# A change to a kernel

A Trainium2 kernel in Tile. Each change is traced through the code before it is run; then its result is given, and at the end why.

## The inputs

From the reference program:

~~~python
D_MODEL = 1024
BATCH = 1
SEQ = 256
DEPTH = 1
N_META = 16
HEAD_DIM = 64
ATTN_HEADS = (D_MODEL // 2) // HEAD_DIM
KV_HEADS = 2
GQA_GROUP = ATTN_HEADS // KV_HEADS
ATTN_WIDTH = ATTN_HEADS * HEAD_DIM
KV_WIDTH = KV_HEADS * HEAD_DIM
LRU_WIDTH = D_MODEL // 2
LRU_BLOCKS = 8
LRU_BLOCK = LRU_WIDTH // LRU_BLOCKS
LRU_C = 8.0
CONV_WIDTH = 4
WINDOW = 128
BLOCK = 128
PAD = BLOCK - N_META
MIX_WIDTH = ATTN_WIDTH + LRU_WIDTH
IN_WIDTH = ATTN_WIDTH + 2 * KV_WIDTH + 2 * LRU_WIDTH
D_FF = 4 * D_MODEL
EPS = 1e-6
NEG = -1e30
HEAD_DIM_2 = 128
N_HEADS_MOBA = 8
N_HEADS_GDN = 8
MOBA_WIDTH = N_HEADS_MOBA * HEAD_DIM_2
GDN_WIDTH = N_HEADS_GDN * HEAD_DIM_2
MOBA_BLOCK = 256
MOBA_TOPK = 3
MOBA_Q_CHUNK = 32
GDN_CHUNK = 64
ROPE_THETA = 10000.0
D_FF_2 = -(-8 * D_MODEL // (3 * 256)) * 256
PLE_DIM = 256
IN_SIZES = (MOBA_WIDTH, MOBA_WIDTH, MOBA_WIDTH, 3 * GDN_WIDTH, GDN_WIDTH,
            N_HEADS_GDN, N_HEADS_GDN, D_MODEL, D_MODEL)
IN_WIDTH_2 = int(sum(IN_SIZES))
def setup_inputs(seed=0):
    out = dict(first_inputs(seed))
    for name, value in second_inputs(seed + 1).items():
        if name != "x":
            out[name + "_2"] = value
    return out
def setup_inputs(seed=0):
    import zlib
    import numpy as np
    out = dict(_drawn_inputs(seed))
    spreads = {}
    factors = {'b_a': 30.738, 'b_x': 8.0, 'attn_sinks': 8.0}
    for name, (base, spread) in spreads.items():
        noise = np.random.default_rng([zlib.crc32(name.encode()), seed]).standard_normal(out[name].shape)
        drawn = base * np.exp(spread * noise) if base else spread * noise
        out[name] = __import__('jax').numpy.asarray(drawn.astype(out[name].dtype))
    for name, factor in factors.items():
        out[name] = (out[name] * factor).astype(out[name].dtype)
    return out
~~~

## The kernel

This version passes the check below. Parts that the changes do not touch are left out, as marked.

~~~python
from contextlib import ExitStack
import numpy as np
import concourse.bass as bass
from concourse import mybir
from concourse._compat import with_exitstack
F32 = mybir.dt.float32
F32R = mybir.dt.float32r
BF16 = mybir.dt.bfloat16
AF = mybir.ActivationFunctionType
ALU = mybir.AluOpType
AX = mybir.AxisListType
PSUM = bass.MemoryType.PSUM
P = 128
D = 1024
KD = D // P
T = 256
NM = 16
GW = 544
TM = T + NM
EPS = 1e-6
NEG = -1e30
NW, NR, NG, TAIL = 9, 3, 38, 5
HOP, AHEAD, SLACK, LEAD, URGENT = 0.2, 1.2, 0.0, 1.4, 2
ADD, SUB, MUL, MAX = ALU.add, ALU.subtract, ALU.mult, ALU.max
CST = {}
_off = 0
for _n, _w in (("mask_a", 144), ("mask_b", 256), ("mask_c", 256), ("mle", 128), ("mgt", 128),
               ("lvl", 3 * 128), ("nsl", 128), ("bd", 128), ("eye", 16), ("tri", 128), ("cos", 256), ("sin", 256)):
    CST[_n] = (_off, _w)
    _off += _w
NCST = _off
VEC = {}
_off = 0
for _n, _w in (("conv_w", 16), ("conv_b", 4), ("b_a", 4), ("b_x", 4), ("lam", 4), ("conv2", 96), ("gdn", 1)):
    VEC[_n] = (_off, _w)
    _off += _w
NVEC = _off
ROWS = {"g_pre_mix": 0, "g_post_mix": 1, "g_pre_ffn": 2, "g_post_ffn": 3, "ln_pre_mix": 4,
        "ln_post_mix": 5, "ln_pre_ffn": 6, "ln_post_ffn": 7, "ln_ple": 8}
WARM = 5
ORDER = "0 1 ga 2 3 pa z gb"
SAME = dict(act=0.1, dve=0.12, pool=0.1, pe=0.0, dma=0.0)
class Clock:
    def __init__(self):
        self.now = dict.fromkeys(("act", "dve", "pool", "pe", "dma"), 0.0)
        self.done, self.read, self.by = {}, {}, {}
        self.bank, self.user = {}, {}
    def of(self, *tiles):
        return max((self.done.get(t.tensor.name, 0.0) for t in tiles), default=0.0)
    def step(self, eng, cost, outs, ins):
        t = self.now[eng]
        for n in ins:
            t = max(t, self.done.get(n, 0.0) + (HOP if self.by.get(n) != eng else SAME[eng]))
            if n in self.bank:
                t = max(t, self.bank[n] if self.user.get(n) != eng else 0.0)
        for n in outs:
            if n in self.bank:
                t = max(t, self.read.get(n, 0.0), self.done.get(n, 0.0) if self.by.get(n) != eng else 0.0)
        end = t + cost
        self.now[eng] = end - 2.0 if eng == "dma" else end
        for n in ins:
            self.read[n] = max(self.read.get(n, 0.0), end)
            if n in self.bank:
                self.bank[n], self.user[n] = end, eng
        for n in outs:
            self.done[n], self.by[n] = end, eng
class Soon(tuple):
    pass
class Timed:
    def __init__(self, clock, eng, name):
        self.clock, self.eng, self.name = clock, eng, name
    def __getattr__(self, op):
        call = getattr(self.eng, op)
        def f(*args, **kw):
            r = call(*args, **kw)
            aps = [(k, x) for k, x in list(enumerate(args)) + list(kw.items()) if hasattr(x, "tensor")]
            outs = [x.tensor.name for k, x in aps if k in (0, "out", "accum_out")]
            ins = [x.tensor.name for k, x in aps if k not in (0, "out", "accum_out")]
            o = args[0] if args else kw["out"]
            n = o.free_size()
            if "dma" in op:
                self.clock.step("dma", 2.0 + 3.1e-6 * n * o.partition_size() * 4, outs, ins)
                return r
            if self.name == "pe":
                if op == "transpose":
                    cost = 0.11
                elif kw["rhs"].dtype == F32R:
                    cost = max(0.104, 0.422e-3 * n)
                else:
                    cost = max(0.207, 1.69e-3 * n)
            elif self.name == "act":
                cost = 0.06 + 0.833e-3 * n + (0.093 if "accum_out" in kw else 0.0)
            elif self.name == "dve":
                m = max(x.free_size() for k, x in aps)
                cost = 0.07 + 1.04e-3 * m + (0.06 if op == "scalar_tensor_tensor" else 0.0)
            else:
                cost = 0.46 if kw.get("op") == ALU.pow else 0.09 + 2.1e-3 * n
            self.clock.step(self.name, cost, outs, ins)
            return r
        return f
@with_exitstack
def griffin_then_moba_gdn_kernel(ctx: ExitStack, tc, a, out):
    nc = tc.nc
    clk = Clock()
    act, dve, pool, pe, dma = (Timed(clk, e, n) for e, n in (
        (nc.scalar, "act"), (nc.vector, "dve"), (nc.gpsimd, "pool"), (nc.tensor, "pe"), (nc.sync, "dma")))
    cp = ctx.enter_context(tc.tile_pool(name="cp", bufs=1))
    wp = ctx.enter_context(tc.tile_pool(name="wp", bufs=NW))
    hp = ctx.enter_context(tc.tile_pool(name="hp", bufs=1))
    pp = ctx.enter_context(tc.tile_pool(name="pp", bufs=8, space=PSUM))
    dp = ctx.enter_context(tc.tile_pool(name="dp", bufs=1, space=bass.MemoryType.DRAM))
    ctx.enter_context(tc.manual_schedule())
    def pt():
        t = pp.tile([P, 512], F32, tag="ps", name="ps")
        clk.bank[t.tensor.name] = 0.0
        return t
    def gt(n=512, dt=F32, nm="g"):
        return hp.tile([P, GW], dt, tag="g", name=nm, bufs=NG)[:, :n]
    def gr(nm="gr"):
        return [gt(dt=F32R, nm=nm) for _ in range(2)]
    def small(nm, shape, bufs=1):
        return hp.tile(list(shape), F32, tag=nm, name=nm, bufs=bufs)
    def a3(ap, n):
        return ap.rearrange("p (a b) -> p a b", a=n)
    def bc4(ap, n=4):
        return ap.unsqueeze(1).to_broadcast([P, n, ap.shape[1]])
    def bcr(ap, n, w=P):
        return ap.unsqueeze(2).to_broadcast([P, n, w])
    def blk(j):
        return slice(j * P, (j + 1) * P)
    def sub(tiles, k):
        if k // 2 >= len(tiles) or tiles[k // 2] is None:
            return None
        return [x[:, (k % 2) * T:(k % 2 + 1) * T] for x in tiles[k // 2]]
    def mm(o, l, r, start=True, stop=True):
        pe.matmul(o, lhsT=l, rhs=r, start=start, stop=stop)
    def mm3(o, l, r, start, stop):
        mm(o, l[0], r[0], start, False)
        mm(o, l[0], r[1], False, False)
        mm(o, l[1], r[0], False, stop)
    def hilo(src, hi, lo, eng=None):
        act.activation(hi, src, AF.Copy)
        (eng or dve).tensor_tensor(lo, src, hi.bitcast(F32), op=SUB)
    def tr4(src):
        ps = pt()
        for j in range(4):
            pe.transpose(ps[:, blk(j)], src[:, blk(j)], ident)
        return ps
    ident = cp.tile([P, P], F32, name="ident")
    cst = cp.tile([P, NCST], F32, name="cst")
    vec = cp.tile([P, NVEC], F32, name="vec")
    bcv = cp.tile([P, 24], F32, name="bcv")
    mhalf = cp.tile([P, 8], F32, name="mhalf")
    ones = cp.tile([P, 1], F32, name="ones")
    def C(n, i=0, w=None):
        o, full = CST[n]
        return cst[:, o + i:o + i + (full if w is None else w)]
    def V(n, i, w=1):
        o, _ = VEC[n]
        return vec[:, o + i:o + i + w]
    jobs, posts, sides = [], [], []
    END = object()
    pos = dict(dma=0, prep=0, base=0, use=0, free=0)
    flat, raws, wts, half, extras, lows = [], {}, {}, [], {}, []
    def job(srcs, fn):
        jobs.append((srcs, fn))
    def weight_dma():
        i = pos["dma"]
        if i < len(flat):
            raws[i] = wp.tile([P, D], F32, tag="raw", name="raw", bufs=NR)
            clk.now["dma"] = max([clk.now["dma"]] + lows[i - NR:i - NR + 1] * (i >= NR))
            dma.dma_start(raws[i], flat[i])
            pos["dma"] += 1
            if i in extras:
                extras[i]()
    def low_eng(i):
        return pool if i < 2 else dve
    def prep():
        i = pos["prep"]
        if not half:
            assert i < pos["free"] + NW
            while pos["dma"] <= i:
                weight_dma()
            half[:] = [wp.tile([P, D], F32R, tag=n, name=n) for n in ("whi", "wlo")]
            hilo(*[x[:, 0:512] for x in [raws[i]] + half], low_eng(i))
            return
        hilo(*[x[:, 512:D] for x in [raws.pop(i)] + half], low_eng(i))
        lows.append(clk.of(half[1]))
        wts[i] = tuple(half)
        half.clear()
        pos["prep"] += 1
        while pos["dma"] < min(len(flat), pos["prep"] + NR):
            weight_dma()
    def arrival():
        return clk.of(raws[pos["prep"]]) if pos["prep"] in raws else 1e9
    def prefetch():
        while pos["prep"] < min(len(flat), pos["free"] + NW) and (
                pos["prep"] < pos["use"] + URGENT or
                max(clk.now["act"], clk.now["dve"], arrival()) < clk.now["pe"] + AHEAD):
            prep()
    def weight(j):
        i = pos["base"] + j
        pos["use"] = max(pos["use"], i + 1)
        while pos["prep"] <= i:
            prep()
        return wts[i]
    def free(j):
        pos["free"] = pos["base"] + j
        for i in [i for i in wts if i < pos["free"]]:
            del wts[i]
    def advance(s):
        y = next(s[1], END)
        if y is END:
            sides.remove(s)
        else:
            s[0] = () if y is None else y if isinstance(y, (tuple, list)) else (y,)
        return y is not END and y is not None
    def side(g, first=False):
        s = [(), g]
        sides.insert(0 if first else len(sides), s)
        advance(s)
    def tick(weights=True):
        for fn in posts[:]:
            posts.remove(fn)
            fn()
        for s in sides[:]:
            while s in sides and clk.of(*s[0]) + HOP <= clk.now["pe"] + (LEAD if isinstance(s[0], Soon) else SLACK):
                if not advance(s):
                    break
        if weights:
            prefetch()
    def idle():
        for fn in posts[:]:
            posts.remove(fn)
            fn()
        ts = [clk.of(*s[0]) + HOP for s in sides]
        if ts:
            i = ts.index(min(ts))
            clk.now["pe"] = max(clk.now["pe"], ts[i])
            advance(sides[i])
        prefetch()
    def run():
        for srcs, _ in jobs:
            flat.extend(srcs)
        for srcs, fn in jobs:
            if pos["base"]:
                tick()
            fn()
            free(len(srcs))
            pos["base"] += len(srcs)
        while posts or sides:
            idle()
    def kview(w, n):
        return [[x[:, i * (D // n):(i + 1) * (D // n)] for i in range(n)] for x in w]
    def gain(n, scale=None, eng=dma):
        t = [gt(nm="gain") for _ in range(2)]
        for j in range(2):
            eng.dma_start(t[j], a["rows"][ROWS[n], j * 512:(j + 1) * 512].partition_broadcast(P))
            if scale is not None:
                pool.tensor_scalar(t[j], t[j], scale, None, op0=MUL)
        return t
    def pow_mhalf(dst, ss, scale, eps, eng):
        r, c = ss.shape
        ms = small("ms", (P, 8), 8)
        eng.tensor_scalar(ms[:r, :c], ss, scale, eps, op0=MUL, op1=ADD)
        pool.tensor_tensor(dst, ms[:r, :c], mhalf[:r, :c], op=ALU.pow)
    def sq_half(ss, j, src):
        r = src.shape[0]
        junk = hp.tile([P, 512], BF16, tag="junk", name="junk", bufs=2)
        act.activation(junk[:r], src, AF.Square, scale=1.0 / 32, accum_out=ss[:r, j:j + 1])
    def rstd(ss, r, eps):
        ms = small("ms", (P, 8), 8)
        dve.scalar_tensor_tensor(ms[:r, 0:1], in0=ss[:r, 0:1], scalar=eps, in1=ss[:r, 1:2], op0=ADD, op1=ADD)
        pool.tensor_tensor(ms[:r, 1:2], ms[:r, 0:1], mhalf[:r, 0:1], op=ALU.pow)
        return ms[:r, 1:2]
    def norm_of(hv, eps=EPS):
        ss = small("ss", (P, 2), 8)
        for j in range(2):
            sq_half(ss, j, hv[j])
        return rstd(ss, hv[0].shape[0], eps)
    def now(g):
        for _ in g:
            pass
    def u_T(us, dst, col):
        r = us[0].shape[0]
        for j in range(2):
            yield us[j]
            ps = a3(pt(), 4)
            for k in range(4):
                pe.transpose(ps[:, k, :r], us[j][:, blk(k)], ident[:r, :r])
            hilo(ps[:, :, :r], dst[0][:, 4 * j:4 * j + 4, col:col + r], dst[1][:, 4 * j:4 * j + 4, col:col + r])
    def uT_tiles():
        return [hp.tile([P, KD, TM], F32R, tag=f"uT{i}", name=f"uT{i}") for i in range(2)]
    def ucol(u, c0, n):
        return lambda k: [x[:, k, c0:c0 + n] for x in u]
    def ws_pair(src, rhs, post):
        st = {}
        def fn(m):
            if m == 0:
                st["ps"] = pt()
            w = kview(weight(0), KD)
            for k in range(KD):
                mm3(st["ps"][:, m * T:(m + 1) * T], [x[k] for x in w], when(lambda: rhs(k)), k == 0, k == KD - 1)
                if k % 2:
                    tick()
            if m == 1:
                posts.append(lambda: post(st["ps"]))
        for m in range(2):
            job([src[m]], lambda m=m: fn(m))
    def ws_one(src, rhs, n, post):
        def fn():
            ps = pt()
            w = kview(weight(0), KD)
            for k in range(KD):
                mm3(ps[:, :n], [x[k] for x in w], rhs()(k), k == 0, k == KD - 1)
                if k % 2:
                    tick()
            posts.append(lambda: post(ps))
        job([src], fn)
    def tok_mm(ps, t, kk, w, u, cols=slice(0, 512)):
        w = kview(w, 2)
        for k in range(2):
            mm3(ps[t][:, 0:cols.stop - cols.start], [x[:, 2 * kk + k, blk(t)] for x in u], [x[k][:, cols] for x in w],
                kk == 0 and k == 0, kk == 3 and k == 1)
            tick()
    def tok_group(src, u, post):
        st = {}
        def fn(kk):
            if kk == 0:
                st["ps"] = [pt(), pt()]
            for t in range(2):
                tok_mm(st["ps"], t, kk, weight(0), u())
                if kk == 3:
                    posts.append(lambda t=t: post(st["ps"], t))
        for kk in range(4):
            job([src[kk]], lambda kk=kk: fn(kk))
    def tok_split(groups, after=None, cut=()):
# ... lines 338 to 340 left out
            def part(g, t, ks):
                u = U.get("next") or U["u"]
                for kk in ks:
                    c = 0
                    for x, n in zip(ps[g][t], widths[g]):
                        cols = slice(c, c + n)
                        tok_mm({t: x}, t, kk, weight(4 * g + kk), u, cols)
                        if kk == 3:
                            posts.append(lambda x=x, cols=cols: groups[g][1]({t: x}, t, *([cols] if cut else [])))
                        c += n
# ... lines 351 to 366 left out
    def when(u):
        while u() is None:
            idle()
        return u()
    def ko1(acc, w, u, j, t, first, last):
        mm3(acc[t][j], [x[:, blk(t)] for x in u], [x[j] for x in w], first, last)
    def ko(acc, src, u, first):
        def fn():
            if first:
                acc[:] = [[pt(), pt()] for t in range(2)]
            w = kview(weight(0), 2)
            for t in range(2):
                for j in range(2):
                    ko1(acc, w, when(u), j, t, first, False)
                    tick()
        job([src], fn)
    ready = {}
    def ko_tail(acc, srcs, us, chain):
        n = len(srcs)
        def fn():
            ready.update({0: False, 1: False})
            fin = set()
            for t in range(2):
                for j in range(2):
                    for i in range(n):
                        ko1(acc, kview(weight(i), 2), when(us[i]), j, t, False, i == n - 1)
                        if t and j:
                            free(i + 1)
                        tick()
                    fin.add((t, j))
                    if j == 0:
                        side(chain(acc, t, fin), True)
        job(list(srcs), fn)
    def chain_norm(g1, hv, eps, g2, dst, raw_T=False):
        def chain(acc, t, fin):
            ss = small("ss", (P, 2), 8)
            m = []
            for j in range(2):
                while (t, j) not in fin:
                    yield
                yield Soon([acc[t][j]])
                m.append(gt(nm="m"))
                sq_half(ss, j, acc[t][j])
                dve.tensor_tensor(m[j], acc[t][j], g1[j], op=MUL)
            yield Soon([ss])
            rs = rstd(ss, P, eps)
            yield Soon([rs])
            s2 = small("ss", (P, 2), 8)
            for j in range(2):
                dve.scalar_tensor_tensor(hv[t][j], in0=m[j], scalar=rs, in1=hv[t][j], op0=MUL, op1=ADD)
                if not raw_T:
                    sq_half(s2, j, hv[t][j])
            us = hv[t]
            if not raw_T:
                yield Soon([s2])
                rs = rstd(s2, P, EPS)
                us = []
                yield Soon([rs])
                for j in range(2):
                    us.append(gt(nm="u"))
                    dve.scalar_tensor_tensor(us[j], in0=hv[t][j], scalar=rs, in1=g2[j], op0=MUL, op1=MUL)
            yield from u_T(us, dst(), t * P)
            ready[t] = True
        return chain
    def softplus(dst, src, n):
        e = small("sp_e", (P, 16))[:, :n]
        act.activation(e, src, AF.Abs)
        act.activation(e, e, AF.Exp, scale=-1.0)
        s = small("sp_s", (P, 16))[:, :n]
        dve.tensor_scalar(s, e, 2.0, None, op0=ADD)
        dve.reciprocal(s, s)
        pool.tensor_tensor(s, s, e, op=MUL)
        s2 = small("sp_s2", (P, 16))[:, :n]
        pool.tensor_tensor(s2, s, s, op=MUL)
        p = small("sp_p", (P, 16))[:, :n]
        pool.tensor_scalar(p, s2, 2.0 / 19, None, op0=MUL)
        for c in (17, 15, 13, 11, 9, 7, 5, 3, 1):
            pool.tensor_scalar(p, p, 2.0 / c, None, op0=ADD)
            pool.tensor_tensor(p, p, s if c == 1 else s2, op=MUL)
        pool.tensor_scalar(s, src, 0.0, None, op0=MAX)
        pool.tensor_tensor(dst, s, p, op=ADD)
    def softmax4(parts, scale, sink, norm):
        mx = small("s_m", (P, 4), 4)
        sm = small("s_r", (P, 8), 4)
        for i, (s, src, mask, red) in enumerate(parts):
            dve.scalar_tensor_tensor(s, in0=src, scalar=scale, in1=mask, op0=MUL, op1=ADD)
            for x, (c0, c1) in red:
                dve.tensor_reduce(mx[:, c0:c1], x, axis=AX.X, op=MAX)
        if sink is not None:
            dve.tensor_tensor(a3(mx, 2), a3(mx, 2), sink, op=MAX)
        dve.tensor_scalar(mx, mx, -1.0, None, op0=MUL)
        yield mx
        for k, x in enumerate(norm):
            act.activation(x, x, AF.Exp, bias=mx[:, k:k + 1], accum_out=sm[:, k:k + 1])
        if sink is not None:
            dve.tensor_tensor(a3(mx, 2), a3(mx, 2), sink, op=ADD)
            act.activation(sm[:, 4:8], mx, AF.Exp)
        yield sm
        if sink is not None:
            dve.tensor_tensor(sm[:, 0:4], sm[:, 0:4], sm[:, 4:8], op=ADD)
        dve.reciprocal(sm[:, 0:4], sm[:, 0:4])
        for k, x in enumerate(norm):
            eng = pool if k < 2 else dve
            eng.tensor_scalar(x, x, sm[:, k:k + 1], None, op0=MUL)
        yield norm
    hh = [hp.tile([P, D], F32, name=f"h{t}") for t in range(2)]
    h = [[x[:, 0:512], x[:, 512:1024]] for x in hh]
    e_d = dp.tile([P, 2048], F32, name="e_d")
    praw = gt()
    wab = [gt() for i in range(2)]
    U = {}
    G = {}
    xmt = wp.tile([P, D], F32, tag="raw", name="xmt", bufs=NR)
    xm = [xmt[:NM, j * 512:(j + 1) * 512] for j in range(2)]
    dma.dma_start(xmt[:33], a["meta"])
    dma.dma_start(hh[0], a["x"][0:P, :])
    dma.dma_start(ident, a["ident"])
    dma.dma_start(praw, a["pT"])
    warm = small("warm", (P, P))
    dve.memset(warm, 1.0)
    dve.memset(mhalf, -0.5)
    dve.memset(ones, 1.0)
    hb, nl, spl, c4 = (small(n, (P, w)) for n, w in (("hb", 8), ("nl", 4), ("spl", 4), ("c4", 8)))
    def lru_consts():
        dve.tensor_scalar(hb, V("b_a", 0, 8), 0.5, None, op0=MUL)
        dve.tensor_scalar(nl, V("lam", 0, 4), -1.0, None, op0=MUL)
        softplus(spl, nl, 4)
        pool.tensor_scalar(c4[:, 0:4], spl, -4.0, None, op0=MUL)
        pool.tensor_scalar(c4[:, 4:8], spl, 4.0, None, op0=MUL)
    def x_dma():
        dma.dma_start(hh[1], a["x"][P:T, :])
    def vec_dma():
        dma.dma_start(vec, a["vec"])
    def attn_dma():
        dma.dma_start(bcv, a["bc"].partition_broadcast(P))
        dma.dma_start(cst[:, :400], a["cst"][:, :400])
    def cst_dma():
        dma.dma_start(cst[:, 400:], a["cst"][:, 400:])
    extras.update({0: x_dma, 1: vec_dma, 3: lambda: dma.dma_start(wab[0], a["wab"][0]), 4: lambda: dma.dma_start(wab[1], a["wab"][1]),
                   7: attn_dma, 20: cst_dma})
    def start():
        u = U["u"] = uT_tiles()
        for _ in range(NR - 1):
            weight_dma()
        gps = [pt(), pt()]
        for _ in range(WARM):
            mm(gps[0][:, 0:P], warm, warm)
        for j in range(2):
            mm(gps[j], warm[32:33, :], xmt[32:33, j * 512:(j + 1) * 512])
        def square(hv):
            ss = small("ss", (P, 2), 8)
            for j in range(2):
                sq_half(ss, j, hv[j])
            return ss
        def scaled(hv, rs):
            r = hv[0].shape[0]
            us = [gt(nm="u")[:r] for j in range(2)]
            for j in range(2):
                dve.scalar_tensor_tensor(us[j], in0=hv[j], scalar=rs, in1=gps[j][:r], op0=MUL, op1=MUL)
            return us
        accs = [[pt(), pt()] for t in range(2)]
        def ple(c, ts):
            for t in ts:
                for j in range(2):
                    ko1(accs, kview(weight(c), 2), [x[:, c * T:(c + 1) * T] for x in pT], j, t, c == 0, c == 1)
        ssm, ss0 = square(xm), square(h[0])
        rsm, rs0 = rstd(ssm, NM, EPS), rstd(ss0, P, EPS)
        pT = gr()
        hilo(praw, *pT, pool)
        us0 = scaled(h[0], rs0)
        usm = scaled(xm, rsm)
        prep()
        weight(0)
        now(u_T(us0, u, NM))
        ss1 = square(h[1])
        now(u_T(usm, u, 0))
        rs1 = rstd(ss1, P, EPS)
        us1 = scaled(h[1], rs1)
        ple(0, (0,))
        weight(1)
        now(u_T(us1, u, NM + P))
        ple(0, (1,))
        prep()
        prep()
        ple(1, (0, 1))
        def spill():
            lru_consts()
            for t in range(2):
                for j in range(2):
                    yield
                    ev = gt(nm="ev")
                    act.activation(ev, accs[t][j], AF.Copy)
                    k = 2 * t + j
                    dma.dma_start(e_d[:, k * 512:(k + 1) * 512], ev)
        side(spill())
    job([a["wple"][0], a["wple"][1]], start)
    w1 = a["w1in"]
    S1 = dict(q=[], kv=[], mix=[None] * 4, lru=[], conv=[])
    def uc(c0, n):
        return lambda k: [x[:, k, c0:c0 + n] for x in U["u"]]
    def kv_post(c, ps):
        t = gt(TM)
        act.activation(t, ps[:, :TM], AF.Copy)
        S1["kv"].append(t)
        if c == 1:
            side(v_tok(t))
    def v_tok(vT):
        yield vT
        ps = pt()
        pe.transpose(ps[:NM, 0:P], vT[:, 0:NM], ident)
        for t in range(2):
            pe.transpose(ps[:, blk(1 + t)], vT[:, NM + t * P:NM + (t + 1) * P], ident)
        vtok = S1["vtok"] = a3(gt(3 * P), 3)
        dve.tensor_copy(vtok[:NM, 0, :], ps[:NM, 0:P])
        dve.tensor_copy(vtok[:, 1:3, :], a3(ps[:, P:3 * P], 2))
    def attn(j):
        qt, kT = S1["q"][j], S1["kv"][0]
        yield qt, kT
        pss = [pt(), pt()]
        for t in range(2):
            for b in range(2):
                r = slice(64 * b, 64 * b + 64)
                c, c0 = (slice(0, 144), 0) if t == 0 else (slice(144, 400), NM)
                mm(pss[b][:, c], qt[r, blk(t)], kT[r, c0:c0 + c.stop - c.start])
        sink = bcv[:, j:j + 5:4].unsqueeze(2).to_broadcast([P, 2, 2])
        s = [gt(400), gt(400)]
        pr = [s[b][:, c] for b in range(2) for c in (slice(0, 144), slice(144, 400))]
        yield from softmax4([(s[b], pss[b][:, 0:400], C("mask_a", 0, 400),
                              [(pr[2 * b + t], (2 * b + t, 2 * b + t + 1)) for t in range(2)]) for b in range(2)],
                            0.125, sink, pr)
        ps = [pt(), pt()]
        pT_ = [gt(), gt()]
        for b in range(2):
            p0, p1 = pr[2 * b:2 * b + 2]
            pe.transpose(ps[0][:, blk(b)], p0[:, NM:144], ident)
            pe.transpose(ps[0][:NM, blk(2 + b)], p0[:, 0:NM], ident)
            for kt in range(2):
                pe.transpose(ps[1][:, blk(2 * b + kt)], p1[:, blk(kt)], ident)
        act.activation(pT_[0][:, 0:T], ps[0][:, 0:T], AF.Copy)
        act.activation(pT_[0][:NM, T:], ps[0][:NM, T:], AF.Copy)
        act.activation(pT_[1], ps[1], AF.Copy)
        while "vtok" not in S1:
            yield
        vtok = S1["vtok"]
        yield [vtok] + pT_
        po = pt()
        for b in range(2):
            r = slice(64 * b, 64 * b + 64)
            def pv(i, k, n=P):
                return pT_[i][:n, blk(k)]
            mm(po[r, 0:P], vtok[:NM, 0, r], pv(0, 2 + b, NM), True, False)
            mm(po[r, 0:P], vtok[:, 1, r], pv(0, b), False, True)
            mm(po[r, P:T], vtok[:, 1, r], pv(1, 2 * b), True, False)
            mm(po[r, P:T], vtok[:, 2, r], pv(1, 2 * b + 1), False, True)
        if S1["mix"][j // 2] is None:
            S1["mix"][j // 2] = gr("mixT")
        hilo(po[:, :T], *sub(S1["mix"], j))
    def q_post(c, ps):
        x = gt()
        act.activation(x, ps, AF.Copy)
        S1["q"] += [x[:, 0:T], x[:, T:2 * T]]
        for m in range(2):
            side(attn(2 * c + m))
    def xr_post(j, ps):
        c, m = divmod(j, 2)
        if m == 0:
            S1["lru"].append(dict(xc=gt(GW), at=gt(GW), m2=gt(GW), th=[gt(GW), gt(GW)]))
        L = S1["lru"][c]
        cols = slice(m * TM, (m + 1) * TM)
        x = L["xc"][:, cols]
        act.activation(x, ps[:, :TM], AF.Identity, scale=V("conv_w", 12 + j), bias=V("conv_b", j))
        for s in (1, 2, 3):
            dve.scalar_tensor_tensor(x[:, s:], in0=ps[:, :TM - s], scalar=V("conv_w", 4 * (3 - s) + j),
                                     in1=x[:, s:], op0=MUL, op1=ADD)
        side(lru_gates(L, j, cols))
    def lru_gates(L, j, cols):
        yield L["xc"]
        pg = []
        for i in range(2):
            pg.append(pt())
            mm(pg[i][:, :TM], wab[i][:, blk(j)], L["xc"][:, cols])
        for i in range(2):
            act.activation(L["th"][i][:, cols], pg[i][:, :TM], AF.Tanh, scale=0.5, bias=hb[:, 4 * i + j:4 * i + j + 1])
        act.activation(L["at"][:, cols], L["th"][0][:, cols], AF.Exp, scale=c4[:, j:j + 1], bias=c4[:, j:j + 1])
        act.activation(L["th"][0][:, cols], L["th"][0][:, cols], AF.Tanh, scale=c4[:, 4 + j:5 + j],
                       bias=c4[:, 4 + j:5 + j])
        if j % 2 == 0:
            return
        yield L["at"], L["th"][0], L["th"][1]
        pool.tensor_tensor(L["m2"], L["at"], L["at"], op=MUL)
# ... lines 657 to 671 left out
    def yr_post(c, ps):
        y, y2 = gt(), gt()
        act.activation(y, ps, AF.Copy)
        act.activation(y2, ps, AF.Square)
        side(rec(c, y, y2))
    def rec(c, y, y2):
# ... lines 678 to 686 left out
        yield S1["lru"][c]["m2"]
        pool.tensor_tensor(a3(y, 2), a3(y, 2), a3(S1["lru"][c]["m2"], 2)[:, :, NM:], op=MUL)
        yield y
        t = gr("mixT")
# ... lines 691 to 696 left out
    for c in range(2):
        ws_pair(w1[6 + 2 * c:8 + 2 * c], uc(NM, T), lambda ps, c=c: q_post(c, ps))
    for c in range(2):
        ws_pair(w1[10 + 2 * c:12 + 2 * c], uc(NM, T), lambda ps, c=c: yr_post(c, ps))
    def gains(*names):
        def load():
            for key, n in names:
                new = gain(n)
                if key in G:
                    G[key][:] = new
                else:
                    G[key] = new
        return load
    def new_u():
        if "next" not in U:
            U["next"] = uT_tiles()
        return U["next"]
    def boundary_chain(eps):
        g1, g2 = [None, None], [None, None]
        return g1, g2, chain_norm(g1, h, eps, g2, new_u)
    def kouter(src, us, chain, load):
        acc = []
        n = len(us)
        for c in range(n - TAIL):
            ko(acc, src[c], us[c], c == 0)
            if c == 0:
                posts_at(load)
        ko_tail(acc, [src[c] for c in range(n - TAIL, n)], us[n - TAIL:], chain)
    def posts_at(fn):
        srcs, body = jobs[-1]
        def wrapped():
            posts.append(fn)
            body()
        jobs[-1] = (srcs, wrapped)
    def load_gains(pairs_):
        def load():
            for dst, n in pairs_:
                dst[:] = gain(n)
        return load
    g1, g2, ch = boundary_chain(EPS)
    kouter(a["w1out"], [lambda c=c: sub(S1["mix"], c) for c in range(8)], ch,
           load_gains([(g1, "g_post_mix"), (g2, "g_pre_ffn")]))
    def hm4(t, r, hms):
        ps = tr4(r)
        for c in range(2):
            hilo(a3(ps[:, c * T:(c + 1) * T], 2), *[a3(x, 2)[:, :, blk(t)] for x in hms[c]])
# ... lines 743 to 746 left out
        def u_of(k):
            return lambda: sub(hms, k)
# ... lines 749 to 762 left out
    def hm_of(r, c, hms):
        t = gr("hm")
        hilo(r, *t)
        hms[c] = t
    def first1(hms):
        def post(ps, t):
            if t == 0:
                hms[0], hms[1] = gr("hm"), gr("hm")
            x = gt()
            act.activation(x, ps[t], AF.Relu)
            dve.tensor_tensor(x, x, x, op=MUL)
            def g_():
                yield x
                hm4(t, x, hms)
            side(g_())
        tok_split([(a["ff1t"][0], post)])
    def up1(c, hms):
        def post(ps):
            r = gt()
            act.activation(r, ps, AF.Relu)
            dve.tensor_tensor(r, r, r, op=MUL)
            hm_of(r, c, hms)
        ws_pair(a["ff1"][2 * c:2 * c + 2], uc(0, T), post)
    g1, g2, ch = boundary_chain(EPS)
    ffn(16, first1, up1, a["ff2"], ch, load_gains([(g1, "g_post_ffn"), (g2, "ln_pre_mix")]))
    beta, hbeta, gl, xx, eg, es = (small(n, (P, 2, 8)) for n in ("beta", "hbeta", "gl", "xx", "eg", "es"))
    glr = [hp.tile([P, 2, 8], F32R, name=f"glr{i}") for i in range(2)]
    mle = hp.tile([P, P], F32R, name="mle")
    nbe, ea, hgn = small("nbe", (P, 8)), small("ea", (P, 8)), small("hgn", (P, 1))
    def f2(ap):
        return ap.rearrange("p a b -> p (a b)")
    def gdn_gates():
        raw = gt(P)
        act.dma_start(raw, a["wba"])
        yield raw
        wba = [x[:, :P] for x in gr()]
        hilo(raw, *wba)
        yield wba
        ps = pt()
# ... lines 802 to 824 left out
        ps = pt()
        mm(ps[:, 0:16], C("mle"), f2(gl))
        mm(ps[:, 16:32], C("mgt"), f2(gl))
        act.activation(f2(eg), ps[:, 0:16], AF.Exp)
        act.activation(f2(es), ps[:, 16:32], AF.Exp)
        dve.scalar_tensor_tensor(nbe, in0=beta[:, 1, :], scalar=-1.0, in1=eg[:, 1, :], op0=MUL, op1=MUL)
    def rope_half(ps, t, dst):
        x = a3(ps[t], 4)
        dve.tensor_tensor(a3(dst, 4), x, bc4(C("cos", t * P, P)), op=MUL)
        tmp = gt()
        for i in range(2):
            dve.tensor_tensor(a3(tmp, 4)[:, :, 64 * i:64 * i + 64], x[:, :, 64 - 64 * i:128 - 64 * i],
                              bc4(C("sin", t * P + 64 * i, 64)), op=MUL)
        pool.tensor_tensor(dst, dst, tmp, op=ADD)
    def moba2(q, k, v, i, dst):
# ... lines 840 to 852 left out
        for t in range(2):
            n = (t + 1) * P
            for b in range(2):
                mm(pss[t][:, b * n:(b + 1) * n], qk[0][:, blk(2 * b + t)], qk[1][:, b * T:b * T + n])
        s = [gt(T), gt()]
        pr = [s[t][:, b * n:(b + 1) * n] for t, n in ((0, P), (1, T)) for b in range(2)]
# ... lines 859 to 871 left out
        for b in range(2):
            mm(po[:, b * T:b * T + P], v[0][:, c[b]], pT_[0][:, blk(b)])
            for kt in range(2):
                mm(po[:, b * T + P:(b + 1) * T], v[kt][:, c[b]], pT_[1][:, blk(2 * b + kt)], kt == 0, kt == 1)
        t = gr("yaT")
        hilo(po, *t)
        dst.append(t)
    S2 = dict(ya=[], yb=[None] * 4, ma=[], gz=[], tgb=[], mg=[], qkv=[{}, {}], f=[None] * 4)
    def tok_post(n, i, ps, t):
        x = S2["qkv"][i].setdefault(n, [None, None])
        x[t] = gt()
        if n == "v":
            act.activation(x[t], ps[t], AF.Copy)
        else:
            rope_half(ps, t, x[t])
        if n == "v" and t == 1:
            grp = [S2["qkv"][i][m] for m in "qkv"]
            for j in range(2):
                side(moba2(*grp, j, S2["ya"]))
            S2["qkv"][i] = None
    def tok_args(n, i):
        return a["w2" + n][i], lambda ps, t: tok_post(n, i, ps, t)
# ... lines 894 to 896 left out
    def tanh_post(lst):
        def post(ps):
            t = gt()
            act.activation(t, ps, AF.Tanh, scale=0.5)
            lst.append(t)
        return post
    def pa_post(c):
        def post(ps):
            dve.scalar_tensor_tensor(S2["ma"][c], in0=S2["ma"][c], scalar=1.0, in1=ps, op0=ADD, op1=MUL)
        return post
    def z_post(ps):
        th = gt()
        act.activation(th, ps, AF.Tanh, scale=0.5)
        dve.scalar_tensor_tensor(th, in0=th, scalar=1.0, in1=ps, op0=ADD, op1=MUL)
        S2["gz"].append(th)
    def pb_post(c):
        def post(ps):
            tg = S2["tgb"][c]
            dve.scalar_tensor_tensor(tg, in0=tg, scalar=1.0, in1=ps, op0=ADD, op1=MUL)
            pool.tensor_tensor(tg, tg, S2["ma"][c], op=ADD)
            def g_():
                yield tg
                t = gr("mgT")
                hilo(tg, *t)
                S2["mg"].append(t)
            side(g_())
        return post
# ... lines 924 to 958 left out
    def flat_rows(sc):
        return sc.rearrange("(j b) (r c) -> (b r) j c", j=4, r=16)
    def gdn(f, p):
# ... lines 962 to 964 left out
        yield sq, k2
        st, rqk, aq = small("st", (P, 8), 2), small("rqk", (P, 8), 2), small("aq", (P, 4), 4)
        ss = pt()
        for j in range(4):
            mm(ss[:, j:j + 1], sq[:, blk(j)], ones)
        kt = tr4(k2)
        dve.tensor_copy(st[:, 0:4], ss[:, 0:4])
# ... lines 972 to 977 left out
        for i in range(2):
            mm(pd, mle, gm[i], i == 0, i == 1)
        dec = gt()
        act.activation(dec, pd, AF.Exp)
# ... lines 982 to 995 left out
        A = gt()
        pg = pt()
        for j in range(4):
            mm(pg[:, blk(j)], knT[:, blk(j)], knT[:, blk(j)])
        for j in range(4):
            dve.scalar_tensor_tensor(A[:, blk(j)], in0=pg[:, blk(j)],
# ... lines 1002 to 1004 left out
        for j in range(4):
            mm(pg[:, blk(j)], q2[:, blk(j)], knT[:, blk(j)])
        at = dec
        dve.tensor_tensor(at, pg, dec, op=MUL)
        def level(lv):
            m = gt()
            pool.tensor_tensor(a3(m, 4), a3(A, 4), bc4(C("lvl", lv * P, P)), op=MUL)
            return m
        sc = [dp.tile([32, T], F32, name=f"sc{p}{i}") for i in range(2)]
        X, Y, W = gt(), gt(), gt()
# ... lines 1015 to 1043 left out
        for lv in range(3):
# ... lines 1045 to 1053 left out
            for j in range(4):
                mm(pq[:, blk(j)], M[:, blk(j)], Y[:, blk(j)])
            Q = gt()
            act.activation(Q, pq, AF.Copy)
            yield X, Q
            py = pt()
            for j in range(4):
                mm(py[:, blk(j)], X[:, blk(j)], Q[:, blk(j)])
            dve.tensor_tensor(Y, Y, py, op=SUB)
        del W, w, cmp
# ... lines 1064 to 1067 left out
        for i in range(2):
            mm(pv[:, blk(i)], Y[:, blk(2 * i)], vb[:, blk(2 * i)])
        for i in range(2):
            pe.transpose(pv[:, blk(2 + i)], knT[:, blk(2 * i)], ident)
# ... lines 1072 to 1075 left out
        for i in range(2):
            mm(pS[:, blk(i)], ks[:, blk(i)], vn[:, blk(2 * i)])
        S = ks[:, T:2 * T]
        act.activation(S, pS[:, 0:T], AF.Copy)
        yield S
        pr = pt()
        for i in range(2):
            mm(pr[:, blk(i)], knT[:, blk(2 * i + 1)], S[:, blk(i)])
        for i in range(2):
            mm(pr[:, blk(2 + i)], q2[:, blk(2 * i + 1)], S[:, blk(i)])
        R = gt()
        for i in range(2):
# ... lines 1088 to 1092 left out
        for i in range(2):
            mm(pv[:, blk(i)], Y[:, blk(2 * i + 1)], R[:, blk(i)])
        act.activation(a3(vn, 4)[:, 1::2, :], a3(pv[:, 0:T], 2), AF.Copy)
        yield vn
        po = pt()
        for j in range(4):
            mm(po[:, blk(j)], atT[:, blk(j)], vn[:, blk(j)])
        o = gt()
        act.activation(a3(o, 4)[:, 0::2, :], a3(po, 4)[:, 0::2, :], AF.Copy)
        dve.tensor_tensor(a3(o, 4)[:, 1::2, :], a3(po, 4)[:, 1::2, :], a3(R[:, T:], 2), op=ADD)
        yield o
        so, ro = small("so", (P, 4), 2), small("ro", (P, 4), 2)
        for j in range(4):
            act.activation(vn[:, blk(j)], o[:, blk(j)], AF.Square, accum_out=so[:, j:j + 1])
        yield so
        dve.tensor_tensor(so, so, aq, op=MUL)
        dve.tensor_tensor(so, so, aq, op=MUL)
        pow_mhalf(ro, so, 1.0 / P, EPS, dve)
        yield ro
        dve.tensor_tensor(ro, ro, aq, op=MUL)
# ... lines 1113 to 1122 left out
    def pairs_of(src, rhs, post, cs=range(4)):
        for c in cs:
            ws_pair(src[2 * c:2 * c + 2], rhs, post(c))
    def qkv_jobs(p):
        for q in range(3):
            ws_pair(a["w2qkv"][6 * p + 2 * q:6 * p + 2 * q + 2], uc(0, T), qkv_post(p, q))
    for part in ORDER.split():
        if part == "ga":
            pairs_of(a["w2ga"], uc(0, T), lambda c: tanh_post(S2["ma"]))
        elif part == "pa":
            pairs_of(a["w2pa"], lambda k: sub(S2["ya"], k), pa_post)
        elif part == "z":
            pairs_of(a["w2z"], uc(0, T), lambda c: z_post)
        elif part == "gb":
            pairs_of(a["w2gb"], uc(0, T), lambda c: tanh_post(S2["tgb"]))
        else:
            qkv_jobs(int(part))
    pairs_of(a["w2pb"], lambda k: sub(S2["yb"], k), pb_post)
    g1, g2, ch = boundary_chain(4 * EPS)
    kouter(a["w2out"], [lambda c=c: sub(S2["mg"], c) for c in range(8)], ch,
           load_gains([(g1, "ln_post_mix"), (g2, "ln_pre_ffn")]))
    def first2(hms):
        st = {}
        def post_g(ps, t):
            x = gt()
            act.activation(x, ps[t], AF.Tanh, scale=0.5)
            dve.scalar_tensor_tensor(x, in0=x, scalar=1.0, in1=ps[t], op0=ADD, op1=MUL)
            st[t] = x
        def post_u(ps, t):
            if t == 0:
                hms[0], hms[1] = gr("hm"), gr("hm")
            dve.tensor_tensor(st[t], st[t], ps[t], op=MUL)
            def g_():
                yield st[t]
                hm4(t, st[t], hms)
            side(g_())
        tok_split([(a["ffgt"][0], post_g), (a["ffut"][0], post_u)])
    def up2(c, hms):
        st = {}
        def post_g(ps):
            r = st["r"] = gt()
            act.activation(r, ps, AF.Tanh, scale=0.5)
            dve.scalar_tensor_tensor(r, in0=r, scalar=1.0, in1=ps, op0=ADD, op1=MUL)
        def post_u(ps):
            r = st["r"]
            dve.tensor_tensor(r, r, ps, op=MUL)
            hm_of(r, c, hms)
        ws_pair(a["ffg"][2 * c:2 * c + 2], uc(0, T), post_g)
        ws_pair(a["ffu"][2 * c:2 * c + 2], uc(0, T), post_u)
    g1 = [None, None]
    E = []
    def load_e():
        load_gains([(g1, "ln_post_ffn")])()
        g = gain("ln_ple", 0.5)
        def g_():
            for t in range(2):
                ev = [gt(nm="e") for j in range(2)]
                for j in range(2):
                    k = 2 * t + j
                    dma.dma_start(ev[j], e_d[:, k * 512:(k + 1) * 512])
                yield ev
                rs = norm_of(ev)
                yield rs
                for j in range(2):
                    dve.scalar_tensor_tensor(ev[j], in0=ev[j], scalar=rs, in1=g[j], op0=MUL, op1=MUL)
                E.append(ev)
        side(g_())
    ffn(11, first2, up2, a["ffdown"], chain_norm(g1, h, 4 * EPS, None, new_u, True), load_e)
    def fin(j):
        def post(ps, t, c):
            r = gt()[:, c]
            act.activation(r, ps[t][:, 0:c.stop - c.start], AF.Tanh, scale=0.5)
            dve.scalar_tensor_tensor(r, in0=r, scalar=1.0, in1=E[t][j][:, c], op0=ADD, op1=MUL)
            (dve if t else pool).tensor_tensor(r, r, h[t][j][:, c], op=ADD)
            dma.dma_start(out[blk(t), j * 512 + c.start:j * 512 + c.stop], r)
        return post
    tok_split([(a["wpg"][j], fin(j)) for j in range(2)], cut=([512], [256, 256]))
    run()
def _ws(w):
    k, n = w.shape
    return np.ascontiguousarray(
        w.reshape(k // P, P, n // P, P).transpose(2, 1, 0, 3)).reshape(n // P, P, k)
def _ko(w):
    return np.ascontiguousarray(w.reshape(w.shape[0] // P, P, w.shape[1]))
def _tok(w):
    k, n = w.shape
    return np.ascontiguousarray(
        w.reshape(4, 2, P, n // 512, 512).transpose(3, 0, 2, 1, 4)).reshape(n // 512, 4, P, 1024)
def _constants():
    i = np.arange(P)
    c = {}
    q, k = i[:, None], i[None, :]
    c["mask_a"] = np.concatenate([np.where(q - np.arange(NM)[None, :] < P - NM, 0.0, NEG),
                                  np.where(k <= q, 0.0, NEG)], axis=1)
    c["mask_b"] = np.concatenate([np.where(k > q, 0.0, NEG), np.where(k <= q, 0.0, NEG)], axis=1)
    c["mask_c"] = np.concatenate([np.zeros((P, P)), np.where(k <= q, 0.0, NEG)], axis=1)
    c["mle"] = (q <= k) * 1.0
    c["mgt"] = (q > k) * 1.0
    c["lvl"] = np.concatenate([((q >> (s + 1)) == (k >> (s + 1))) & ((q >> s) & 1 == 1) & ((k >> s) & 1 == 0)
                               for s in (4, 5, 6)], axis=1) * 1.0
    c["bd"] = ((q >> 4) == (k >> 4)) * 1.0
    c["nsl"] = c["bd"] * (q > k) * -1.0
    c["eye"] = ((q & 15) == np.arange(16)[None, :]) * 1.0
    c["tri"] = (k <= q) * 1.0
    inv = np.float32(1.0) / np.float32(10000.0) ** (np.arange(0, P, 2, dtype=np.float32) / np.float32(P))
    ang = np.arange(T, dtype=np.float32)[:, None] * inv.astype(np.float32)[None, :]
    cos, sin = np.cos(ang), np.sin(ang)
    c["cos"] = np.concatenate([cos, cos], 1).reshape(2, P, P).transpose(1, 0, 2).reshape(P, 2 * P)
    c["sin"] = np.concatenate([-sin, sin], 1).reshape(2, P, P).transpose(1, 0, 2).reshape(P, 2 * P)
    return np.ascontiguousarray(np.concatenate([c[n] for n in CST], axis=1).astype(np.float32))
def layout(inp):
    inp = {k: np.asarray(v) for k, v in inp.items()}
    o = {}
    o["x"] = np.ascontiguousarray(inp["x"][0])
    o["meta"] = np.concatenate([inp["meta_tokens"], np.zeros((16, D), np.float32), inp["g_pre_mix"]])
    w = inp["w_in"][0]
    qp = [w[:, 64 * hd:64 * (hd + 1)] for j in range(4) for hd in (j, 4 + j)]
    o["w1in"] = _ws(np.concatenate([w[:, 768:1280], w[:, 512:768]] + qp + [w[:, 1280:1792]], axis=1))
    w = inp["w_out"][0]
    qp = [w[64 * hd:64 * (hd + 1)] for j in range(4) for hd in (j, 4 + j)]
    o["w1out"] = _ko(np.concatenate(qp + [w[512:]], axis=0))
    o["ff1"], o["ff1t"] = _ws(inp["w_ff1"][0]), _tok(inp["w_ff1"][0][:, :512])
    o["ff2"] = _ko(inp["w_ff2"][0])
    wab = np.zeros((P, 8, P), np.float32)
    for i, n in enumerate(("w_a", "w_x")):
        for b in range(8):
            r = 64 * (b % 2)
            wab[r:r + 64, 4 * i + b // 2, r:r + 64] = inp[n][0, b]
    o["wab"] = np.ascontiguousarray(wab.reshape(P, 2, 512).transpose(1, 0, 2))
    w = inp["w_in_2"][0]
    o["w2q"], o["w2k"], o["w2v"] = (_tok(w[:, i * D:(i + 1) * D]) for i in range(3))
    g = w[:, 3072:6144].reshape(D, 3, 4, 256).transpose(0, 2, 1, 3).reshape(D, 3072)
    o["w2qkv"] = _ws(g)
    o["w2z"] = _ws(w[:, 6144:7168])
    o["wba"] = np.ascontiguousarray(w[:, 7168:7184].reshape(8, P, 16).transpose(1, 0, 2)).reshape(P, P)
    o["w2ga"], o["w2gb"] = _ws(w[:, 7184:8208]), _ws(w[:, 8208:9232])
    o["w2pa"], o["w2pb"] = _ws(inp["w_proj_a_2"][0]), _ws(inp["w_proj_b_2"][0])
    o["w2out"] = _ko(inp["w_out_2"][0])
    o["ffg"], o["ffu"] = _ws(inp["w_ffn_gate_2"][0]), _ws(inp["w_ffn_up_2"][0])
    o["ffgt"], o["ffut"] = _tok(inp["w_ffn_gate_2"][0][:, :512]), _tok(inp["w_ffn_up_2"][0][:, :512])
    o["ffdown"] = _ko(inp["w_ffn_down_2"][0])
    o["wple"] = _ko(inp["w_ple_2"][0])
    o["wpg"] = _tok(inp["w_ple_gate_2"][0])
    o["pT"] = np.ascontiguousarray(inp["p_2"][0, 0].T.reshape(2, P, T).transpose(1, 0, 2)).reshape(P, 512)
    def cols(v, n):
        return v.reshape(-1, n, P).transpose(2, 0, 1).reshape(P, -1)
    c2 = inp["conv_w_2"][0].reshape(4, 24, P).transpose(2, 1, 0).reshape(P, 96)
    o["vec"] = np.ascontiguousarray(np.concatenate(
        [cols(inp["conv_w"][0], 4)] + [cols(inp[n][0], 4) for n in ("conv_b", "b_a", "b_x", "lru_lambda")] + [c2, inp["gdn_norm_2"][0][:, None]], 1))
    o["bc"] = np.concatenate([inp["attn_sinks"][0], inp["a_log_2"][0], inp["dt_bias_2"][0]])
    o["rows"] = np.concatenate([inp[n] for n in (
        "g_pre_mix", "g_post_mix", "g_pre_ffn", "g_post_ffn", "ln_pre_mix_2", "ln_post_mix_2",
        "ln_pre_ffn_2", "ln_post_ffn_2", "ln_ple_2")], axis=0)
    o["cst"] = _constants()
    o["ident"] = np.eye(P, dtype=np.float32)
    return o
def kernel(**inputs):
    import concourse.bacc as bacc
    import concourse.tile as tile
    from concourse.bass_utils import run_bass_kernel_spmd
    nc = bacc.Bacc("TRN2", target_bir_lowering=False, num_devices=1)
    arrays, aps = {}, {}
    for name, arr in layout(inputs).items():
        arrays["in_" + name] = arr
        aps[name] = nc.dram_tensor("in_" + name, arr.shape, F32, kind="ExternalInput").ap()
    out = nc.dram_tensor("out_0", (T, D), F32, kind="ExternalOutput").ap()
    with tile.TileContext(nc) as tc:
        griffin_then_moba_gdn_kernel(tc, aps, out)
    r = run_bass_kernel_spmd(nc, [arrays], core_ids=[0])
    return r.results[0]["out_0"].reshape(1, T, D)
~~~

## The check

Each version is built for the chip and then run in the instruction-level simulator with its race detector on. The run must end, and the outputs must be finite and agree with the reference within bounds. A version can fail by a data race, a semaphore race, a deadlock, NaN or inf, wrong values, a read of memory that it has not written, or a refusal by the build. The simulator fills memory that was never written with NaN and refuses most reads of bytes that still belong to an earlier tile. Tile gives a tile its slot at its first write; tiles of one tag take their slots in the order in which the code first writes them, while other ready work may be reordered; a deadlock over slots is found when the kernel is built.

## Change 1, to the kernel above

~~~diff
--- before.py
+++ after.py
@@ -37,7 +37,7 @@
 NVEC = _off
 ROWS = {"g_pre_mix": 0, "g_post_mix": 1, "g_pre_ffn": 2, "g_post_ffn": 3, "ln_pre_mix": 4,
         "ln_post_mix": 5, "ln_pre_ffn": 6, "ln_post_ffn": 7, "ln_ple": 8}
-WARM = 5
+WARM, KEEP = 5, 4
 ORDER = "0 1 ga 2 3 pa z gb"
 SAME = dict(act=0.1, dve=0.12, pool=0.1, pe=0.0, dma=0.0)
 class Clock:
@@ -478,11 +478,14 @@
     G = {}
     xmt = wp.tile([P, D], F32, tag="raw", name="xmt", bufs=NR)
     xm = [xmt[:NM, j * 512:(j + 1) * 512] for j in range(2)]
-    dma.dma_start(xmt[:33], a["meta"])
+    grow = wp.tile([P, D], F32, tag="whi", name="grow")
+    dve.memset(grow, 0.0)
+    dma.dma_start(xmt[:NM], a["meta"])
     dma.dma_start(hh[0], a["x"][0:P, :])
+    dma.dma_start(grow[0:1], a["rows"][0:1, :])
     dma.dma_start(ident, a["ident"])
     dma.dma_start(praw, a["pT"])
-    warm = small("warm", (P, P))
+    warm = gt(P, nm="warm")
     dve.memset(warm, 1.0)
     dve.memset(mhalf, -0.5)
     dve.memset(ones, 1.0)
@@ -509,10 +512,14 @@
         for _ in range(NR - 1):
             weight_dma()
         gps = [pt(), pt()]
+        accs = [[pt(), pt()] for t in range(2)]
         for _ in range(WARM):
             mm(gps[0][:, 0:P], warm, warm)
         for j in range(2):
-            mm(gps[j], warm[32:33, :], xmt[32:33, j * 512:(j + 1) * 512])
+            mm(gps[j], warm, grow[:, j * 512:(j + 1) * 512])
+        def keep(n):
+            for _ in range(n):
+                mm(accs[1][1][:, 0:P], warm, warm)
         def square(hv):
             ss = small("ss", (P, 2), 8)
             for j in range(2):
@@ -524,7 +531,6 @@
             for j in range(2):
                 dve.scalar_tensor_tensor(us[j], in0=hv[j], scalar=rs, in1=gps[j][:r], op0=MUL, op1=MUL)
             return us
-        accs = [[pt(), pt()] for t in range(2)]
         def ple(c, ts):
             for t in ts:
                 for j in range(2):
@@ -534,15 +540,15 @@
         pT = gr()
         hilo(praw, *pT, pool)
         us0 = scaled(h[0], rs0)
-        usm = scaled(xm, rsm)
         prep()
         weight(0)
+        keep(KEEP)
         now(u_T(us0, u, NM))
-        ss1 = square(h[1])
-        now(u_T(usm, u, 0))
-        rs1 = rstd(ss1, P, EPS)
+        usm = scaled(xm, rsm)
+        rs1 = rstd(square(h[1]), P, EPS)
         us1 = scaled(h[1], rs1)
         ple(0, (0,))
+        now(u_T(usm, u, 0))
         weight(1)
         now(u_T(us1, u, NM + P))
         ple(0, (1,))
@@ -1234,7 +1240,7 @@
     inp = {k: np.asarray(v) for k, v in inp.items()}
     o = {}
     o["x"] = np.ascontiguousarray(inp["x"][0])
-    o["meta"] = np.concatenate([inp["meta_tokens"], np.zeros((16, D), np.float32), inp["g_pre_mix"]])
+    o["meta"] = np.ascontiguousarray(inp["meta_tokens"])
     w = inp["w_in"][0]
     qp = [w[:, 64 * hd:64 * (hd + 1)] for j in range(4) for hd in (j, 4 + j)]
     o["w1in"] = _ws(np.concatenate([w[:, 768:1280], w[:, 512:768]] + qp + [w[:, 1280:1792]], axis=1))
~~~

### Trace

1. The hunks, in order.
   - `WARM, KEEP = 5, 4` adds a count.
   - Before `start`: `grow`, [128,1024] F32 in `wp` tag "whi" (9 slots), is zeroed, then row 0 is loaded from `a["rows"][0:1, :]`. `xmt` is now loaded only at `[:NM]`. `warm` moves from its own tag to tag "g" (38 slots).
   - `start`, first part: `accs` is created earlier. The two `gps` matmuls become `warm` against `grow`. `keep(n)` writes `accs[1][1][:, 0:P]`.
   - The old creation of `accs` goes.
   - `start`, second part: `usm = scaled(xm, rsm)` moves after the transposes of `us0`, `keep(KEEP)` precedes them, and `u_T(usm, u, 0)` moves after `ple(0, (0,))`.
   - `layout`: `meta` becomes the 16 meta rows alone.

2. Are the `meta` bytes and shape right? The old array was 16 rows of tokens, 16 of zeros and the gain, 33 in all, matching `xmt[:33]`. The new one has 16, matching `xmt[:NM]`. The only other reader of `xmt` rows was `xmt[32:33, ...]`, which the diff removes. `xm` stops at `:NM`. No unwritten row of `xmt` is read.

3. Does `gps` still hold the gain on every partition? `ROWS` puts "g_pre_mix" at 0, and `o["rows"]` concatenates `inp["g_pre_mix"]` first, so `rows[0:1]` is that gain. `grow` is zero except for row 0. `warm` is 128×128 ones. The Trainium skill's TensorE page says a matmul computes `lhsT.T @ rhs`, so each output partition is 1·g plus 127 products 1·0, which is g. Without the memset rows 1 to 127 would be NaN; `dve.memset(grow, 0.0)` covers all 128 rows. The row DMA overlaps the memset's bytes and follows it in code, so Tile orders them, and both matmuls come after both. Operands are F32 in SBUF and the output is 512 columns, one bank.

4. Do the warm-up products spoil `gps[0]`? Five matmuls write columns 0 to 127 with start; the next matmul writes all 512 with start. Same engine, and PSUM writes land in issue order. Closed.

5. `keep`: four matmuls with start and stop into `accs[1][1][:, 0:P]`, values 128. The first real write to that bank is `ple(0, (1,))`, where `ko1(..., c == 0, c == 1)` gives `mm3` start=True over all 512 columns. The first product overwrites, and the other five over c=0,1 add. No group is open on that bank between: the keep products end before it, and `ple(0, (0,))` writes `accs[0][0]` and `accs[0][1]` only. `spill` reads only after `ple(1, (0, 1))`. Values stay right.

6. PSUM slots, tag "ps", 8 of them. First-write order is now `gps[0]`, `gps[1]`, `accs[1][1]`, two from `u_T(us0)`, `accs[0][0]`, `accs[0][1]`, two from `usm`, two from `us1`, `accs[1][0]`. Could the early hold of `accs[1][1]` starve a later tile? Without releasing `gps`, the live count through the `usm` transposes is 2+1+2 (if those of `us0` linger) +2+2 = 9. But the `us0` pair is released by `hilo`, and the last reader of `gps` is `us1 = scaled(h[1], rs1)`, printed before `ple(0, (0,))`. So at most 4 accumulators plus transients are needed. A strictly rotating assignment would put the eleventh tile on the slot of `accs[1][1]`; slots come from a free pool, so that does not arise.

7. Tag "whi". `grow` takes one of 9 slots. `prep` asserts `i < pos["free"] + NW`, which allows nine weights at once, ten tiles with `grow`. Is there a cycle? The readers of `grow` are the two `gps` matmuls, at the head of `start`, before any `prep()`. The tenth tile can reuse that slot once they finish, and they wait only on the row DMA and memsets. `grow` is F32 and the weights F32R, both 4 bytes, so the slot size is unchanged.

8. Tag "g". `warm` is written after no earlier g-tile needs it, and its last read is `keep(KEEP)`. Its memset covers exactly the 128 columns that `gt(P)` returns. The live g-tiles in `start` are `praw`, `wab` ×2, `warm`, `pT` ×2, `us0` ×2, `usm` ×2, `us1` ×2: 12 of 38.

9. Tag "raw", 3 slots: `xmt`, raw0, raw1 after `range(NR - 1)`. `weight(0)` finishes `prep` of 0, pops raw0 and, with `pos["prep"]` = 1, issues DMAs while `pos["dma"]` < 4: raw2 and raw3. raw2 can take raw0's slot. raw3 needs that of `xmt` or raw1. Formerly the last read of `xmt`, in `usm`, stood before `weight(0)`; now it stands after. Can raw3 block `usm`? `usm` runs on DVE and needs `rsm`, `gps` and the DVE work before it. `rsm` and `gps` rest on DMAs issued earlier: `xmt`, `grow`. The DVE work before it includes low halves of `u_T(us0)`, which need PE transposes of `us0`, `ident` and ACT; none waits on raw3. `prep` for i < 2 uses pool, also fed by raw0. So raw3 waits on the sync queue while DVE reaches `usm`, then `xmt` is released.

10. What sits behind raw3 on that queue? `extras[3]`, the load of `wab[0]`, first read in `lru_gates`. `x_dma` is `extras[0]`, issued after raw0, so `h[1]` for `square(h[1])` is not behind raw3. No cycle in the printed dependencies. The one reservation is whether the slot allocator, under `manual_schedule`, lets DVE work be placed past the waiting DMA. First writes of one tag are held to code order, and `usm` belongs to tag "g", not "raw", so it may go ahead.

11. Moved reads. `us1` needs `rs1`, from `square(h[1])`, printed on the line before. `u_T(usm, u, 0)` writes columns 0 to 15 and `u_T(us1, u, NM + P)` columns 144 to 271; `u_T(us0, u, NM)` fills 16 to 143. All 272 are written before job 1 reads `U["u"]`. `ple(0, (0,))` calls `weight(0)`, already prepared and not yet freed, and reads `pT`, written by `hilo(praw, *pT, pool)`. `accs` is now defined before both `keep` and `ple`.

12. PSUM collisions: `keep` on PE writes a bank nobody else reads then; `usm` on DVE reads the `gps` banks after their last matmul. Tile orders same-bank pairs within a tile, and two live tiles do not share a bank.

13. The modelled clock shifts slightly, so `prefetch` and `tick` may emit later work in a different order. `ffn`, `tok_split` and `rec` are partly left out, so peak "g" use later cannot be summed; `warm` holds no slot after `start`, so nothing printed adds pressure there.

14. Weighing: values, shapes and first writes all close. The riskiest new access is the write of raw3 while `xmt` awaits its reader; it closes because `usm = scaled(xm, rsm)` depends on nothing queued behind raw3. A slot deadlock there or from shifted emission remains the most likely failure. The forecast is a pass.

Verdict before the run: it passes the check (chance of passing: 77 in 100).

### Result

The version deadlocked.

~~~text
DeadlockException: Deadlock detected!
Tile raw_164 (needed by I-165, InstDMACopy from kernel.py::75) is waiting for a slot of tag 'raw' (without tag= or offset=, a tile's tag is its name) of pool 'wp' (bufs=3); all of that tag's slots are held by raw_116, raw_162, xmt_83.
If the tiles on a line above must be live at the same time, raise bufs= for their tag or give some of them another tag.
  line 1295, in kernel: with tile.TileContext(nc) as tc:
~~~

## Trying a fix

The message says that `raw_164` finds the three `raw` slots of `wp` held by `raw_116`, `raw_162` and `xmt_83`. `range(NR - 1)` issues two weights beside `xmt`. `weight(0)` completes the first `prep`, pops raw0 and issues raw2 and raw3, because `pos["prep"] + NR` is 4. raw2 takes raw0's slot; raw3, the refused `raw_164`, needs a fourth. raw1's readers come with `weight(1)`, and the last reader of `xmt` is `usm = scaled(xm, rsm)`, which change 1 moved behind `weight(0)`. Here the slot request is not passed by that later reader, contrary to steps 9 and 10. A repair must keep `xmt` out of the three slots that the weight stream fills. Placing it in tag "wlo", as `grow` is in "whi", keeps the new order and adds no space.

~~~diff
--- before.py
+++ after.py
@@ -477,5 +477,5 @@
     U = {}
     G = {}
-    xmt = wp.tile([P, D], F32, tag="raw", name="xmt", bufs=NR)
+    xmt = wp.tile([P, D], F32, tag="wlo", name="xmt")
     xm = [xmt[:NM, j * 512:(j + 1) * 512] for j in range(2)]
     grow = wp.tile([P, D], F32, tag="whi", name="grow")
~~~

After each completed `prep` at most three raw weights are live, so tag "raw" suffices, and every reader of a reused slot is already issued. Tag "wlo" has nine slots of the same 4-byte size; `start` prepares three weights, so four are in use, and `usm` is issued before a tenth is asked for. PSUM peaks at seven of eight. What remains is a fault hidden by the first one, such as a slot shortage after a shifted emission order; it weighs little. Chance of passing: 88 in 100.

The patched version passed the check.

The run confirms that, with `xmt` in tag "wlo", the build finds no deadlock over slots and the outputs pass; the patched version was not run on a chip. The patch cures the fault for the check and leaves every line of change 1 in place. It gives up one of the nine "wlo" slots until `usm` has read `xmt`. Keeping `xmt` out of the "raw" slots is one repair and not the only one: with `usm` ahead of `weight(0)`, as in the kernel above, `xmt` built in tag "raw". The try's count of seven PSUM tiles is not borne out for `start` either. In code order `start` holds at most four at once, and the use of later parts rests partly on lines left out. That `tc.manual_schedule()` has a part in holding the later reader back is inferred from the failed build, and this run did not test it alone.

## Why change 1 failed

The rule that decides the case comes from the printed check: a tile needs its slot at its first write, and a deadlock over slots is found when the kernel is built. The last read of a holder must therefore be placed before the write that needs its slot. Before the change `usm = scaled(xm, rsm)` stood ahead of `prep()` and `weight(0)`, so `xmt` could be released before the fourth weight was loaded. That the later `usm` was not placed ahead of the blocked DMA is inferred from `tc.manual_schedule()` and the failure.

On a chip. The build stops while the instructions are being ordered, so no program exists and nothing reaches a chip.

The trace in hindsight. Step 9 found the right place but argued from data dependencies and the DVE work before `usm`, with "raw3 waits on the sync queue while DVE reaches `usm`", and step 10 drew "No cycle in the printed dependencies" without the order of first writes in tag "g", where `usm` comes after `wab[0]`, whose load is queued behind raw3. Slots are given while the build orders instructions, so the wait is not a runtime wait on one queue.

Step 10 named this as "The one reservation" and closed it with "so it may go ahead". That was a promise without support from the code. The printed `ctx.enter_context(tc.manual_schedule())` was the warning. In code order all three holders still have readers to come when raw 3 is first written. Step 14 repeats the unsupported closure.

The value and shape arguments of steps 2 to 5 hold, and the patched version, which keeps the rest of the change, showed no second fault.

To carry over. When a change under `tc.manual_schedule()` moves a tile's last read past code that first-writes more tiles of its tag, count the slots in code order, and for each first write that finds every slot of the tag held, check that the last read of a holder does not wait, by data, by its engine's order or by the slot order of a tag, on that write or on work behind it on its engine. Do not rely on the later reader being placed ahead of the blocked write.
